# A change to a kernel

A Trainium2 kernel in raw Bass. Each change is traced through the code before it is run; then its result is given, and at the end why.

## The inputs

From the reference program:

~~~python
D_MODEL = 1024
BATCH = 1
SEQ = 256
DEPTH = 2
CHUNK = 64
N_A_LAYERS = DEPTH // 2
N_B_LAYERS = DEPTH - N_A_LAYERS
HEAD_DIM = 64
N_HEADS_A = D_MODEL // HEAD_DIM
N_HEADS_B = D_MODEL // HEAD_DIM
N_KV_HEADS_B = 4
GROUP_B = N_HEADS_B // N_KV_HEADS_B
WINDOW = 128
WINDOW_CHUNKS = WINDOW // CHUNK
Q_BLOCK = 128
D_FF = 2816
RMS_EPS = 1e-6
MACARON_WEIGHT = 0.5
N_NORMS = 6
kernel_name = "yoco_fox_swa_sink_macaron"
_drawn_inputs = setup_inputs
def setup_inputs(seed: int = 0) -> dict:
    key = jax.random.key(seed)
    ks = jax.random.split(key, 16)
    D, F = D_MODEL, D_FF
    hd_a = N_HEADS_A * HEAD_DIM
    hd_b = N_HEADS_B * HEAD_DIM
    kv_b = N_KV_HEADS_B * HEAD_DIM
    nrm = lambda k, shape, fan_in: jax.random.normal(k, shape, jnp.float32) * fan_in ** -0.5
    return {
        "x": jax.random.normal(ks[0], (BATCH, SEQ, D), jnp.float32),
        "ffn_w_gate": nrm(ks[1], (DEPTH, 2, D, F), D),
        "ffn_w_up": nrm(ks[2], (DEPTH, 2, D, F), D),
        "ffn_w_down": nrm(ks[3], (DEPTH, 2, F, D), F),
        "norm_g": 1.0 + 0.05 * jax.random.normal(ks[4], (DEPTH, N_NORMS, D), jnp.float32),
        "a_w_in": nrm(ks[5], (N_A_LAYERS, D, 3 * hd_a + N_HEADS_A), D),
        "a_b_f": jax.random.uniform(ks[6], (N_A_LAYERS, N_HEADS_A), jnp.float32, 1.0, 6.0),
        "a_w_o": nrm(ks[7], (N_A_LAYERS, hd_a, D), hd_a),
        "kv_norm_g": 1.0 + 0.05 * jax.random.normal(ks[8], (D,), jnp.float32),
        "b_w_kv": nrm(ks[9], (D, 2 * kv_b), D),
        "b_w_q": nrm(ks[10], (N_B_LAYERS, D, hd_b), D),
        "b_sinks": 0.5 * jax.random.normal(ks[11], (N_B_LAYERS, N_HEADS_B), jnp.float32),
        "b_w_o": nrm(ks[12], (N_B_LAYERS, hd_b, D), hd_b),
    }
def setup_inputs(seed=0):
    import zlib
    import numpy as np
    out = dict(_drawn_inputs(seed))
    spreads = {}
    factors = {}
    for name, (base, spread) in spreads.items():
        noise = np.random.default_rng([zlib.crc32(name.encode()), seed]).standard_normal(out[name].shape)
        drawn = base * np.exp(spread * noise) if base else spread * noise
        out[name] = __import__('jax').numpy.asarray(drawn.astype(out[name].dtype))
    for name, factor in factors.items():
        out[name] = (out[name] * factor).astype(out[name].dtype)
    return out
~~~

## The kernel

This version passes the check below. Parts that the changes do not touch are left out, as marked.

~~~python
from contextlib import ExitStack
import numpy as np
import concourse.bass as bass
from concourse import mybir
F32 = mybir.dt.float32
F32R = mybir.dt.float32r
ALU = mybir.AluOpType
ACT = mybir.ActivationFunctionType
AX = mybir.AxisListType
P = 128
NB = 2
D = 1024
DC = D // P
F = 2816
FC = 256
STEPS = F // FC
DH = 64
H = D // DH
PAIRS = H // 2
KVH = 4
COLS = 512
RING = 3
DMAS = 2
EPS = 1e-6
SEG = 3 * P
MASKED = -1.0e38
FAR = 1.0e38
GAINS = 3
GU = (0, 1)
HT = 2
Y = 4
SC = (0, 1)
PTB = (2, 3)
OT = 4
CB = 6
V0_BANKS = (2, 3)
FIRST_ROWS = (5, 6)
Q1_BANKS = (7, 6)
ROWS = (5, 7)
def constants():
    k, s = np.arange(P)[:, None], np.arange(P)[None, :]
    ident = np.eye(P)
    tri = k <= s
    diag = np.where(s <= k, 0.0, MASKED)
    causal = np.concatenate([diag, np.zeros((P, P)), diag], 1)
    q0, q1, keys = k, k + P, np.arange(2 * P)[None, :]
    def band(q, key):
        near = (key // 64 <= q // 64) & (key // 64 >= q // 64 - 1)
        return np.where(near, np.abs(q - key), FAR)
    dist = np.concatenate([band(q0, keys[:, :P]), band(q1, keys)], 1)
    return np.concatenate([ident, tri, np.ones((P, P)), causal, dist], 1).astype(np.float32)
def trunk(nc, x_in, w_gate, w_up, w_down, norm_g, a_w_in, a_b_f, a_w_o, kv_norm_g, b_w_kv, b_w_q,
          b_sinks, b_w_o, tables, out):
    ctx = ExitStack()
    with ctx:
        def sb(name, shape, dt=F32):
            return ctx.enter_context(nc.sbuf_tensor(name, shape, dt))
        def sem(name):
            return ctx.enter_context(nc.semaphore(name))
# ... lines 60 to 71 left out
        ht_last_lo = sb("ht_last_lo", [P, 2, NB * P], F32R)
        zeros = sb("zeros", [P, COLS], F32R)
        rows = sb("rows", [P, NB, COLS])
        silu = rows[:, 0, :].rearrange("p (t f) -> p t f", t=NB)
# ... lines 76 to 81 left out
        decay = sb("decay", [P, 2, SEG])
        table = sb("table", [P, 3 * P + 2 * SEG])
        ident, tri, ones = table[:, 0:P], table[:, P:2 * P], table[:, 2 * P:3 * P]
        tri_ones = table[:, P:3 * P]
        causal, dist = table[:, 3 * P:3 * P + SEG], table[:, 3 * P + SEG:]
        wf_raw = sb("wf_raw", [P, DC, H])
        wf_hi = sb("wf_hi", [P, DC, P], F32R)
        wf_lo = sb("wf_lo", [P, DC, P], F32R)
        f_rows = sb("f_rows", [H, NB * P])
        fz = sb("fz", [P, 4, NB, H])
        logf = sb("logf", [P, NB, H])
        c_tok = sb("c_tok", [P, NB, H])
        c_t = sb("c_t", [H, NB * P])
        bf = sb("bf", [P, H])
        sinks = sb("sinks", [P, H])
        half_power = sb("half_power", [P, 1])
        unread = sb("unread", [P, 8])
        ss_y = sb("ss_y", [P, NB, 2])
        ss_x = sb("ss_x", [P, NB])
        r_y = sb("r_y", [P, NB])
        r_x = sb("r_x", [P, NB])
        r_tmp = sb("r_tmp", [P, 2, NB])
        mx = sb("mx", [P, 2, 2, NB])
        neg_mx = sb("neg_mx", [P, 2, 2, NB])
        sums = sb("sums", [P, 2, 2, NB])
# ... lines 107 to 109 left out
        ps = ctx.enter_context(nc.psum_tensor("ps", [P, 8, 512], F32))
        raw_landed = [sem(f"raw_landed{i}") for i in range(RING)]
        hi_ready, lo_ready, unit_used = sem("hi_ready"), sem("lo_ready"), sem("unit_used")
        hi_half_ready, lo_half_ready = sem("hi_half_ready"), sem("lo_half_ready")
        x_landed = [sem(f"x_landed{t}") for t in range(NB)]
        gain_landed = [sem(f"gain_landed{i}") for i in range(GAINS)]
        ident_landed, table_landed, small_landed = sem("ident_landed"), sem("table_landed"), sem("small_landed")
        out_done = sem("out_done")
        zeros_ready, wf_hi_ready, wf_ready = sem("zeros_ready"), sem("wf_hi_ready"), sem("wf_ready")
        pool_step, dve_step, act_step = sem("pool_step"), sem("dve_step"), sem("act_step")
        sq_y_ready, r_y_ready, sq_x_ready, r_x_ready = (sem("sq_y_ready"), sem("r_y_ready"), sem("sq_x_ready"),
                                                        sem("r_x_ready"))
        x_ready, xg_ready, xt_raw = sem("x_ready"), sem("xg_ready"), sem("xt_raw")
        xt_hi_ready, xt_ready = sem("xt_hi_ready"), sem("xt_ready")
        gu0_ready, silu_ready, hid_ready, ht_raw = (sem("gu0_ready"), sem("silu_ready"), sem("hid_ready"),
                                                    sem("ht_raw"))
        ht_hi_ready, ht_ready, y0_ready = sem("ht_hi_ready"), sem("ht_ready"), sem("y0_ready")
        f_raw, f_rows_ready, f_t_raw, fz_ready, fe_ready = (sem("f_raw"), sem("f_rows_ready"), sem("f_t_raw"),
                                                            sem("fz_ready"), sem("fe_ready"))
        logf_ready, c_raw, c_ready = sem("logf_ready"), sem("c_raw"), sem("c_ready")
        rows_act, rows_dve, rows_t = sem("rows_act"), sem("rows_dve"), sem("rows_t")
        heads_act, heads_dve = sem("heads_act"), sem("heads_dve")
        cb_raw, decay_ready, sc_raw, logits_done = (sem("cb_raw"), sem("decay_ready"), sem("sc_raw"),
                                                    sem("logits_done"))
        neg_mx_ready, exp_ready, probs_ready = sem("neg_mx_ready"), sem("exp_ready"), sem("probs_ready")
        pt_raw, pt_ready, ot_raw, ot_hi_ready, ot_ready = (sem("pt_raw"), sem("pt_ready"), sem("ot_raw"),
                                                           sem("ot_hi_ready"), sem("ot_ready"))
        N_FFN, N_FOX, N_KV, N_SWA = 3 * STEPS, 16, 2, 8
        U_FFN0 = 0
        U_FOX = U_FFN0 + N_FFN
        U_FFN1 = U_FOX + N_FOX
        U_KV = U_FFN1 + N_FFN
        U_FFN2 = U_KV + N_KV
        U_SWA = U_FFN2 + N_FFN
        U_FFN3 = U_SWA + N_SWA
        U_FFN = [U_FFN0, U_FFN1, U_FFN2, U_FFN3]
        QK = [0, 4, 6, 10]
        V = [2, 8]
        F_OUT, S_OUT = 12, 4
        ROW_ORDER = ["qk0", "v0", "qk1", "qk2", "v1", "qk3", "kv", "q0", "q1"]
        TURN_ORDER = ["qk0", "qk1", "qk2", "qk3", "kv", "q0", "q1"]
        FFN_PREP = [0, 2, 4, 6]
        P_FOX, P_KV, P_SWA = 1, 3, 5
        VERSION = [0, 1, 2, 3, 3, 4, 5]
        GAIN_ROWS = [(0, 0), (0, 1), (0, 2), (0, 3), (0, 4), (0, 5), None, (1, 0), (1, 1), (1, 2), (1, 3), (1, 4),
                     (1, 5)]
        PRE = [0, 2, 4, 6, 7, 9, 11]
        POST = [1, 3, 5, 8, 10, 12]
        BOUNDARY = {1: 0, 2: 1, 3: 2, 5: 3, 6: 4}
        SUBLAYERS = len(POST)
        WEIGHT = [4.0, 1.0, 4.0, 4.0, 1.0, 4.0]
        QS = 2 * NB
        def made(order, name):
            return order.index(name) + 1
        def ot_bank(pair):
            last = pair % PAIRS - (PAIRS - 2)
            return OT if last < 0 else SC[last]
        def turn_banks(name):
            return PTB if name == "q0" else ROWS
        def looped(i):
            return not isinstance(i, int)
# ... lines 171 to 173 left out
            def load_gain(m):
                before = m - GAINS
                if before >= 0 and before in PRE:
                    sp.wait_ge(xg_ready, QS * (PRE.index(before) + 1))
                elif before >= 0:
                    sp.wait_ge(x_ready, QS * (POST.index(before) + 1))
                row = GAIN_ROWS[m]
                src = kv_norm_g if row is None else norm_g[row[0], row[1]]
                sp.dma_start(gains[:, m % GAINS, :], src.partition_broadcast(P)).then_inc(gain_landed[m % GAINS], 16)
            def load(u, pieces, i=0):
                if u >= RING or looped(i):
                    sp.wait_ge(lo_ready, u - RING + 1 + 3 * i)
                for dst, src in pieces:
                    sp.dma_start(dst, src).then_inc(raw_landed[u % RING], 16)
            def columns(u, w, cols, half):
                width = COLS // len(cols)
                load(u, [(w_raw[:, u % RING, :, n * width:(n + 1) * width],
                          w[half * 4 * P:(half + 1) * 4 * P, col:col + width].rearrange("(k p) n -> p k n", p=P))
                         for n, col in enumerate(cols)])
            def gate_up(u, l, j, half, step, i=0):
                rws = slice(half * 4 * P, (half + 1) * 4 * P)
                cols = bass.ds(step * FC, FC)
                load(u, [(w_raw[:, u % RING, :, n * FC:(n + 1) * FC],
                          w[l, j, rws, cols].rearrange("(k p) f -> p k f", p=P))
                         for n, w in enumerate((w_gate, w_up))], i)
            def down(u, l, j, step, i=0):
                load(u, [(w_raw[:, u % RING, 2 * n:2 * n + 2, :].rearrange("p a b -> p (a b)"),
                          w_down[l, j, bass.ds(step * FC + n * P, P), :]) for n in range(2)], i)
            def load_x(t):
                sp.dma_start(x[:, t, :], x_in[0, t * P:(t + 1) * P, :]).then_inc(x_landed[t], 16)
            def ffn(f, next_gains):
                l, j, u = f // 2, f % 2, U_FFN[f]
                gate_up(u, l, j, 0, 0)
                if f == 0:
                    load_x(1)
                gate_up(u + 1, l, j, 1, 0)
                gate_up(u + 2, l, j, 0, 1)
                gate_up(u + 3, l, j, 1, 1)
                down(u + 4, l, j, 0)
                for m in next_gains:
                    load_gain(m)
                with sp.Fori(1, STEPS - 1) as i:
                    gate_up(u + 2, l, j, 0, i + 1, i)
                    gate_up(u + 3, l, j, 1, i + 1, i)
                    down(u + 4, l, j, i, i)
                down(u + 32, l, j, STEPS - 1)
            def output_projection(u, w):
                for n in range(4):
                    col = COLS * (1 - n % 2)
                    columns(u + n, w, [col, col + COLS // 2], n // 2)
# ... lines 224 to 252 left out
        def _(pool):
            steps = [0]
            def chained(ins):
                steps[0] += 1
                ins.then_inc(pool_step, 1)
                pool.wait_ge(pool_step, steps[0])
            def reciprocal_rms(sums_of, dst, ready, n):
                t = n % NB
                chained(sums_of(r_tmp[:, n % 2, t:t + 1]))
                nc.gpsimd.tensor_tensor(dst[:, t:t + 1], r_tmp[:, n % 2, t:t + 1], half_power[:, :],
                                        ALU.pow).then_inc(ready, 1)
            def rms_y(b, t):
                pool.wait_ge(sq_y_ready, QS * b + 2 * t + 2)
                reciprocal_rms(lambda dst: nc.gpsimd.tensor_scalar(dst, ss_y[:, t, 0:1], ss_y[:, t, 1:2],
                                                                   WEIGHT[b] * EPS, ALU.add, ALU.add),
                               r_y, r_y_ready, NB * b + t)
            def rms_x(version, t):
                pool.wait_ge(sq_x_ready, NB * version + t + 1)
                reciprocal_rms(lambda dst: nc.gpsimd.tensor_scalar(dst, ss_x[:, t:t + 1], 1.0 / D, EPS, ALU.mult,
                                                                   ALU.add),
                               r_x, r_x_ready, NB * version + t)
            chained(nc.gpsimd.memset(half_power[:, :], -0.5))
            nc.gpsimd.memset(zeros[:, :].bitcast(F32), 0.0).then_inc(zeros_ready, 1)
            nc.gpsimd.memset(wf_hi[:, :, :].bitcast(F32), 0.0).then_inc(zeros_ready, 1)
            nc.gpsimd.memset(wf_lo[:, :, :].bitcast(F32), 0.0).then_inc(zeros_ready, 1)
            for v in range(SUBLAYERS + 1):
                for t in range(NB if v else 0):
# ... lines 280 to 283 left out
        def _(act):
            act.dma_start(table[:, 0:P], tables[:, 0:P]).then_inc(ident_landed, 16)
            tables_loaded = [0]
            def load_table(func):
                n = tables_loaded[0]
                tables_loaded[0] += 1
                nc.scalar.activation(unread[:, n:n + 1], half_power[:, :], func)
            def split(u, i=0):
                act.wait_ge(raw_landed[u % RING], DMAS * 16 * (u // RING + 1) + DMAS * 16 * i)
                if u >= RING or looped(i):
                    act.wait_ge(unit_used, u - RING + 1 + 3 * i)
                nc.scalar.activation(w_hi[:, u % RING], w_raw[:, u % RING], ACT.Copy).then_inc(hi_ready, 1)
            def split_in_halves(u):
                act.wait_ge(raw_landed[u], DMAS * 16)
                nc.scalar.activation(w_hi[:, u, 0:2], w_raw[:, u, 0:2], ACT.Copy).then_inc(hi_half_ready, 1)
                nc.scalar.activation(w_hi[:, u, 2:4], w_raw[:, u, 2:4], ACT.Copy).then_inc(hi_ready, 1)
            squared = []
            def square(src, dst, ready, value, scale=1.0):
                if squared:
                    act.wait_ge(*squared[-1])
                squared.append((ready, value))
                nc.scalar.activation(squares[:, 0:src.shape[-1]], src, ACT.Square, scale=scale,
                                     accum_out=dst).then_inc(ready, 1)
            def square_y(b, t, half):
                square(ps[:, Y + 2 * t + half, :], ss_y[:, t, half:half + 1], sq_y_ready,
                       QS * b + 2 * t + half + 1, scale=float(np.sqrt(WEIGHT[b] / D)))
            def square_x(version):
                for t in range(NB):
                    if version == 0:
                        act.wait_ge(x_landed[t], 16)
                    else:
                        act.wait_ge(x_ready, QS * (version - 1) + 2 * t + 2)
                    square(x[:, t, :], ss_x[:, t:t + 1], sq_x_ready, NB * version + t + 1)
            def xt_part(k, t, half):
                n = 2 * t + half
                act.wait_ge(xt_raw, QS * k + n + 1)
                nc.scalar.activation(xt_hi[:, k % 2, 4 * half:4 * half + 4, t * P:(t + 1) * P],
                                     ps[:, n, :].rearrange("p (c t) -> p c t", t=P),
                                     ACT.Copy).then_inc(xt_hi_ready, 1)
            def boundary(b, last_unit, k):
                act.wait_ge(y0_ready, b + 1)
                square_y(b, 0, 0)
                square_y(b, 0, 1)
                if k is not None:
                    split(last_unit + 2)
                    xt_part(k, 0, 0)
                act.wait_ge(unit_used, last_unit + 1)
                square_y(b, 1, 0)
                if k is not None:
                    xt_part(k, 0, 1)
                square_y(b, 1, 1)
                if k is not None:
                    split(last_unit + 3)
                    xt_part(k, 1, 0)
                    xt_part(k, 1, 1)
                    square_x(VERSION[k])
            def silu_step(f, u, n, i=0, first=False):
                for t in range(NB):
                    if t == 0:
                        act.wait_ge(gu0_ready, n + 1 + i)
                    else:
                        act.wait_ge(unit_used, u + 1 + 3 * i)
                    if first:
                        act.wait_ge(r_x_ready, NB * VERSION[FFN_PREP[f]] + t + 1)
                    if n > 0 or looped(i):
                        act.wait_ge(hid_ready, NB * (n + i) - NB + t + 1)
                    nc.scalar.activation(silu[:, t, :], ps[:, GU[t], 0:FC], ACT.Silu,
                                         scale=r_x[:, t:t + 1]).then_inc(silu_ready, 1)
            def ht_part(n, i=0, dst=ht_hi):
                act.wait_ge(ht_raw, n + 1 + i)
                nc.scalar.activation(dst[:, :, :], ps[:, HT, :].rearrange("p (c t) -> p c t", c=2),
                                     ACT.Copy).then_inc(ht_hi_ready, 1)
            def ffn(f):
                u, n = U_FFN[f], STEPS * f
                silu_step(f, u + 1, n, first=True)
                split(u + 3)
                ht_part(n)
                split(u + 4)
                with act.Fori(1, STEPS - 1) as i:
                    split(u + 2, i)
                    silu_step(f, u, n, i)
                    split(u + 3, i)
                    ht_part(n, i)
                    split(u + 4, i)
                split(u + 32)
                silu_step(f, u + 30, n + STEPS - 1)
                if f < 3:
                    split(u + 33)
                ht_part(n + STEPS - 1, dst=ht_last_hi)
            def rows_out(last_unit, dst, bank=ROWS[0]):
                act.wait_ge(unit_used, last_unit + 1)
                act.wait_ge(r_x_ready, NB * VERSION[P_FOX if last_unit < U_FFN1 else P_SWA] + NB)
                nc.scalar.activation(dst, ps[:, bank, :], ACT.Copy, scale=r_x[:, 0:1]).then_inc(rows_act, 1)
            def heads_out(name, dst, scale):
                act.wait_ge(rows_t, made(TURN_ORDER, name))
                nc.scalar.activation(dst, ps[:, turn_banks(name)[0], :].rearrange("p (c t) -> p c t", c=2), ACT.Copy,
                                     scale=scale).then_inc(heads_act, 1)
            def exps(pair):
                b, s, windowed = pair % 2, pair % 3, pair >= PAIRS
                act.wait_ge(neg_mx_ready, pair + 1)
                for j in range(2):
                    for t, cols in enumerate((slice(0, P), slice(P, SEG))):
                        last = nc.scalar.activation(probs[:, s, j, cols], probs[:, s, j, cols], ACT.Exp,
                                                    bias=neg_mx[:, b, j, t:t + 1], accum_out=sums[:, b, j, t:t + 1])
                if windowed:
                    last = nc.scalar.activation(sink_e[:, b], sink_d[:, b], ACT.Exp)
                last.then_inc(exp_ready, 1)
            def probs_t_out(pair):
                act.wait_ge(pt_raw, pair + 1)
                if pair >= 2:
                    act.wait_ge(ot_raw, pair - 1)
                for j in range(2):
                    last = nc.scalar.activation(probs_t[:, pair % 2, j, :], ps[:, PTB[j], 0:SEG], ACT.Copy)
                last.then_inc(pt_ready, 1)
            def ot_part(pair):
                act.wait_ge(ot_raw, pair + 1)
                nc.scalar.activation(xt_hi[:, 0, pair % PAIRS, :], ps[:, ot_bank(pair), 0:NB * P], ACT.Copy)\
                  .then_inc(ot_hi_ready, 1)
            def qk_rows_out(g):
                rows_out(U_FOX + QK[g] + 1, rows[:, 0, :], bank=(ROWS if g else FIRST_ROWS)[0])
            def q_out(g):
                heads_out(f"qk{g}", q_t[:, 2 * g:2 * g + 2, :], DH ** -0.5)
# ... lines 406 to 412 left out
            split_in_halves(1)
            square_x(0)
            split(2)
            act.dma_start(table[:, P:], tables[:, P:]).then_inc(table_landed, 16)
            act.dma_start(wf_raw[:, :, :], a_w_in[0, :, 3 * D:3 * D + H].rearrange("(k p) h -> p k h", p=P))\
               .then_inc(small_landed, 16)
            act.dma_start(bf[:, :], a_b_f[0].partition_broadcast(P)).then_inc(small_landed, 16)
            act.dma_start(sinks[:, :], b_sinks[0].partition_broadcast(P)).then_inc(small_landed, 16)
            ffn(0)
            U = U_FOX
            act.wait_ge(small_landed, 48)
            act.wait_ge(zeros_ready, 3)
            nc.scalar.activation(wf_hi[:, :, 0:H], wf_raw[:, :, :], ACT.Copy).then_inc(wf_hi_ready, 1)
            boundary(0, U - 1, P_FOX)
            qk_rows_out(0)
            split(U + 3)
            act.wait_ge(f_raw, 1)
            nc.scalar.activation(f_rows[:, :], ps[0:H, 0, 0:NB * P], ACT.Copy).then_inc(f_rows_ready, 1)
            q_out(0)
            split(U + 4)
            act.wait_ge(fz_ready, 1)
            nc.scalar.activation(fz[:, 2], fz[:, 1], ACT.Exp).then_inc(act_step, 1)
            act.wait_ge(act_step, 1)
            nc.scalar.activation(fz[:, 3], fz[:, 2], ACT.Ln, bias=1.0).then_inc(fe_ready, 1)
            split(U + 5)
            act.wait_ge(c_raw, 1)
            nc.scalar.activation(c_t[:, :], ps[0:H, 1, 0:NB * P], ACT.Copy)
            nc.scalar.activation(c_tok[:, :, :], ps[:, 1, NB * P:NB * P + NB * H].rearrange("p (t h) -> p t h", h=H),
                                 ACT.Copy).then_inc(c_ready, 1)
            load_table(ACT.Exp)
            rows_out(U + V[0] + 1, v_rows[:, 0, 0:COLS], bank=V0_BANKS[0])
            split(U + 6)
            exps(0)
            probs_t_out(0)
            split(U + 7)
            exps(1)
            qk_rows_out(1)
            ot_part(0)
            q_out(1)
# ... lines 452 to 505 left out
            U = U_SWA
# ... lines 507 to 536 left out
        def _(dve):
            steps = [0]
            def chained(ins):
                steps[0] += 1
                ins.then_inc(dve_step, 1)
                dve.wait_ge(dve_step, steps[0])
            def split(u, i=0):
                dve.wait_ge(hi_ready, u + 1 + 3 * i)
                nc.vector.tensor_tensor(w_lo[:, u % RING], w_raw[:, u % RING], w_hi[:, u % RING].bitcast(F32),
                                        ALU.subtract).then_inc(lo_ready, 1)
            def split_half(u, n):
                part = (slice(None), u % RING, slice(2 * n, 2 * n + 2))
                if n == 0 and u < 2:
                    dve.wait_ge(hi_half_ready, u + 1)
                else:
                    dve.wait_ge(hi_ready, u + 1)
                nc.vector.tensor_tensor(w_lo[part], w_raw[part], w_hi[part].bitcast(F32),
                                        ALU.subtract).then_inc(lo_ready if n else lo_half_ready, 1)
            def gain(m, half):
                dve.wait_ge(gain_landed[m % GAINS], 16 * (m // GAINS + 1))
                return gains[:, m % GAINS, half * COLS:(half + 1) * COLS]
            def pregain(k, t, half):
                cols = slice(half * COLS, (half + 1) * COLS)
                nc.vector.tensor_tensor(xg[:, t, cols], x[:, t, cols], gain(PRE[k], half), ALU.mult)\
                  .then_inc(xg_ready, 1)
            def output_times_gain(b, t, half):
                dve.wait_ge(sq_y_ready, QS * b + 2 * t + half + 1)
                steps[0] += 1
                nc.vector.tensor_tensor(xg[:, t, half * COLS:(half + 1) * COLS], ps[:, Y + 2 * t + half, :],
                                        gain(POST[b], half), ALU.mult).then_inc(dve_step, 1)
                return steps[0]
            def residual(b, t, half, step):
                cols = slice(half * COLS, (half + 1) * COLS)
                dve.wait_ge(r_y_ready, NB * b + t + 1)
                dve.wait_ge(dve_step, step)
                nc.vector.scalar_tensor_tensor(out=x[:, t, cols], in0=xg[:, t, cols], scalar=r_y[:, t:t + 1],
                                               in1=x[:, t, cols], op0=ALU.mult, op1=ALU.add).then_inc(x_ready, 1)
            def next_gain(b, k, t, half):
                dve.wait_ge(x_ready, QS * b + 2 * t + half + 1)
                pregain(k, t, half)
            def xt_part(k, t, half):
                n = 2 * t + half
                dve.wait_ge(xt_hi_ready, QS * k + n + 1)
                cols = (slice(None), k % 2, slice(4 * half, 4 * half + 4), slice(t * P, (t + 1) * P))
                nc.vector.tensor_tensor(xt_lo[cols], ps[:, n, :].rearrange("p (c t) -> p c t", t=P),
                                        xt_hi[cols].bitcast(F32), ALU.subtract).then_inc(xt_ready, 1)
            def boundary(b, last_unit, k):
                scaled = [output_times_gain(b, 0, half) for half in range(2)]
                for half in range(2):
                    residual(b, 0, half, scaled[half])
                    next_gain(b, k, 0, half)
                xt_part(k, 0, 0)
                scaled = [output_times_gain(b, 1, 0)]
                xt_part(k, 0, 1)
                split_half(last_unit + 2, 0)
                residual(b, 1, 0, scaled[0])
                next_gain(b, k, 1, 0)
                split_half(last_unit + 2, 1)
                xt_part(k, 1, 0)
                scaled.append(output_times_gain(b, 1, 1))
                residual(b, 1, 1, scaled[1])
                next_gain(b, k, 1, 1)
                xt_part(k, 1, 1)
            def hid_step(n, i=0):
                for t in range(NB):
                    dve.wait_ge(silu_ready, NB * n + t + 1 + NB * i)
                    if n > 0 or looped(i):
                        dve.wait_ge(ht_raw, n + i)
                    nc.vector.scalar_tensor_tensor(out=hid[:, t, :], in0=ps[:, GU[t], FC:2 * FC],
                                                   scalar=r_x[:, t:t + 1], in1=silu[:, t, :], op0=ALU.mult,
                                                   op1=ALU.mult).then_inc(hid_ready, 1)
            def ht_part(n, i=0, hi=ht_hi, lo=ht_lo):
                dve.wait_ge(ht_hi_ready, n + 1 + i)
                nc.vector.tensor_tensor(lo[:, :, :], ps[:, HT, :].rearrange("p (c t) -> p c t", c=2),
                                        hi[:, :, :].bitcast(F32), ALU.subtract).then_inc(ht_ready, 1)
            def ffn(f):
                u, n = U_FFN[f], STEPS * f
                hid_step(n)
                split(u + 3)
                ht_part(n)
                split(u + 4)
                with dve.Fori(1, STEPS - 1) as i:
                    split(u + 2, i)
                    hid_step(n, i)
                    split(u + 3, i)
                    ht_part(n, i)
                    split(u + 4, i)
                split(u + 32)
                hid_step(n + STEPS - 1)
                ht_part(n + STEPS - 1, hi=ht_last_hi, lo=ht_last_lo)
                if f < 3:
                    split(u + 33)
            def rows_out(last_unit, dst, bank=ROWS[1]):
                dve.wait_ge(unit_used, last_unit + 1)
                dve.wait_ge(r_x_ready, NB * VERSION[P_FOX if last_unit < U_FFN1 else P_SWA] + NB)
                nc.vector.tensor_scalar(dst, ps[:, bank, :], r_x[:, 1:2], None, ALU.mult).then_inc(rows_dve, 1)
            def heads_out(name, dst, scale):
                dve.wait_ge(rows_t, made(TURN_ORDER, name))
                nc.vector.tensor_scalar(dst, ps[:, turn_banks(name)[1], :].rearrange("p (c t) -> p c t", c=2), scale, None,
                                        ALU.mult).then_inc(heads_dve, 1)
            def logits(pair):
                p, b, s, windowed = pair % PAIRS, pair % 2, pair % 3, pair >= PAIRS
                if not windowed:
                    dve.wait_ge(cb_raw, p + 1)
                    spread = ps[:, CB, :].rearrange("p (h s) -> p h s", h=2)
                    for cols, src in ((slice(0, P), slice(0, P)), (slice(P, SEG), slice(0, 2 * P))):
                        width = cols.stop - cols.start
                        last = nc.vector.scalar_tensor_tensor(
                            out=decay[:, :, cols], in0=spread[:, :, src], scalar=-1.0,
                            in1=causal[:, cols].unsqueeze(1).to_broadcast([P, 2, width]), op0=ALU.mult, op1=ALU.add)
                    last.then_inc(decay_ready, 1)
                    dve.wait_ge(decay_ready, p + 1)
                dve.wait_ge(sc_raw, pair + 1)
                if pair >= 3:
                    dve.wait_ge(pt_raw, pair - 2)
                for j in range(2):
                    h = 2 * p + j
                    if windowed:
                        slope = float(np.float32(2.0) ** np.float32(-8.0 * (h + 1) / H))
                        last = nc.vector.scalar_tensor_tensor(out=probs[:, s, j, :], in0=dist, scalar=-slope,
                                                              in1=ps[:, SC[j], 0:SEG], op0=ALU.mult, op1=ALU.add)
                    else:
                        for t, cols in enumerate((slice(0, P), slice(P, SEG))):
                            last = nc.vector.scalar_tensor_tensor(
                                out=probs[:, s, j, cols], in0=ps[:, SC[j], cols], scalar=c_tok[:, t, h:h + 1],
                                in1=decay[:, j, cols], op0=ALU.add, op1=ALU.add)
                last.then_inc(logits_done, 1)
                dve.wait_ge(logits_done, pair + 1)
                nc.vector.reduce_max(mx[:, b, :, 0], probs[:, s, :, 0:P], AX.X)
                chained(nc.vector.reduce_max(mx[:, b, :, 1], probs[:, s, :, P:SEG], AX.X))
                if windowed:
                    sink = sinks[:, 2 * p:2 * p + 2].unsqueeze(2).to_broadcast([P, 2, NB])
                    chained(nc.vector.tensor_tensor(mx[:, b], mx[:, b], sink, ALU.max))
                    nc.vector.tensor_tensor(sink_d[:, b], sink, mx[:, b], ALU.subtract)
                nc.vector.tensor_scalar(neg_mx[:, b], mx[:, b], -1.0, None, ALU.mult).then_inc(neg_mx_ready, 1)
            def normalise(pair):
                b, s = pair % 2, pair % 3
                dve.wait_ge(exp_ready, pair + 1)
                if pair >= PAIRS:
                    chained(nc.vector.tensor_tensor(sums[:, b], sums[:, b], sink_e[:, b], ALU.add))
                chained(nc.vector.reciprocal(recip[:, b], sums[:, b]))
                for j in range(2):
                    for t, cols in enumerate((slice(0, P), slice(P, SEG))):
                        last = nc.vector.tensor_scalar(probs[:, s, j, cols], probs[:, s, j, cols],
                                                       recip[:, b, j, t:t + 1], None, ALU.mult)
                last.then_inc(probs_ready, 1)
            def ot_part(pair):
                dve.wait_ge(ot_hi_ready, pair + 1)
                nc.vector.tensor_tensor(xt_lo[:, 0, pair % PAIRS, :], ps[:, ot_bank(pair), 0:NB * P],
                                        xt_hi[:, 0, pair % PAIRS, :].bitcast(F32), ALU.subtract).then_inc(ot_ready, 1)
            def qk_rows_out(g):
                rows_out(U_FOX + QK[g] + 1, rows[:, 1, :], bank=(ROWS if g else FIRST_ROWS)[1])
            def k_out(g):
                heads_out(f"qk{g}", k_t[:, 2 * g:2 * g + 2, :], 1.0)
# ... lines 691 to 705 left out
            U = U_FOX
            dve.wait_ge(wf_hi_ready, 1)
            dve.wait_ge(table_landed, 16)
            nc.vector.tensor_tensor(wf_lo[:, :, 0:H], wf_raw[:, :, :], wf_hi[:, :, 0:H].bitcast(F32),
                                    ALU.subtract).then_inc(wf_ready, 1)
            boundary(0, U - 1, P_FOX)
            split(U + 2)
# ... lines 713 to 716 left out
            f_tok = ps[:, 1, 0:NB * H].rearrange("p (t h) -> p t h", h=H)
            for t in range(NB):
                last = nc.vector.scalar_tensor_tensor(out=fz[:, 0, t, :], in0=f_tok[:, t, :], scalar=r_x[:, t:t + 1],
                                                      in1=bf[:, :], op0=ALU.mult, op1=ALU.add)
            chained(last)
            chained(nc.vector.scalar_tensor_tensor(out=fz[:, 1], in0=fz[:, 0], scalar=-1.0, in1=fz[:, 0],
                                                   op0=ALU.mult, op1=ALU.min))
            nc.vector.tensor_scalar(fz[:, 0], fz[:, 0], 0.0, None, ALU.min).then_inc(fz_ready, 1)
            split(U + 4)
            dve.wait_ge(fe_ready, 1)
            nc.vector.tensor_tensor(logf[:, :, :], fz[:, 0], fz[:, 3], ALU.subtract).then_inc(logf_ready, 1)
            split(U + 5)
            rows_out(U + V[0] + 1, v_rows[:, 1, 0:COLS], bank=V0_BANKS[1])
            logits(0)
            split(U + 6)
            normalise(0)
            logits(1)
            split(U + 7)
            qk_rows_out(1)
            normalise(1)
            ot_part(0)
            k_out(1)
            logits(2)
            split(U + 8)
            normalise(2)
# ... lines 742 to 798 left out
            U = U_SWA
# ... lines 800 to 837 left out
        def _(pe):
            def transpose_x(k, t, half):
                pe.wait_ge(xg_ready, QS * k + 2 * t + half + 1)
                for c in range(4):
                    last = nc.tensor.transpose(ps[:, 2 * t + half, c * P:(c + 1) * P],
                                               xg[:, t, (4 * half + c) * P:(4 * half + c + 1) * P], ident)
                last.then_inc(xt_raw, 1)
            def half_unit(u, t, parity, half, bank, chunks=range(4)):
                slot = u % RING
                for k in chunks:
                    left = (slice(None), parity, 4 * half + k, slice(t * P, (t + 1) * P))
                    start, stop = half == 0 and k == 0, half == 1 and k == 3
                    nc.tensor.matmul(ps[:, bank, :], xt_hi[left], w_hi[:, slot, k, :], start=start, stop=False)
                    nc.tensor.matmul(ps[:, bank, :], xt_hi[left], w_lo[:, slot, k, :], start=False, stop=False)
                    last = nc.tensor.matmul(ps[:, bank, :], xt_lo[left], w_hi[:, slot, k, :], start=False, stop=stop)
                return last
            def unit(u, parity, half, banks, block0_done=None, i=0):
                pe.wait_ge(lo_ready, u + 1 + 3 * i)
                last = half_unit(u, 0, parity, half, banks[0])
                if block0_done is not None:
                    last.then_inc(block0_done, 1)
                half_unit(u, 1, parity, half, banks[1]).then_inc(unit_used, 1)
# ... lines 860 to 871 left out
            def block1_of_first_unit(k, u, parity, bank):
                pe.wait_ge(xt_ready, QS * k + 3)
                half_unit(u, 1, parity, 0, bank, range(2))
                if k > 0:
                    transpose_x(k, 1, 1)
                half_unit(u, 1, parity, 0, bank, range(2, 4)).then_inc(unit_used, 1)
            def first_units(k, u, parity, banks, block0_done=None):
                if k > 0:
                    last = block0_of_first_units(k, u, parity, banks[0])
                else:
                    for t in range(NB):
                        for half in range(2):
                            transpose_x(k, t, half)
                    pe.wait_ge(xt_ready, 2)
                    for half in range(2):
                        pe.wait_ge(lo_half_ready, half + 1)
                        half_unit(u + half, 0, parity, half, banks[0], range(2))
                        pe.wait_ge(lo_ready, u + half + 1)
                        last = half_unit(u + half, 0, parity, half, banks[0], range(2, 4))
                if block0_done is not None:
                    last.then_inc(block0_done, 1)
                block1_of_first_unit(k, u, parity, banks[1])
                pe.wait_ge(xt_ready, QS * k + 4)
                half_unit(u + 1, 1, parity, 1, banks[1]).then_inc(unit_used, 1)
            def keys_values_and_first_units(u):
                k = P_KV
# ... lines 898 to 905 left out
                half_unit(u, 0, 0, 0, GU[0])
                pe.wait_ge(xt_ready, QS * (k + 1) + 2)
                pe.wait_ge(lo_ready, u + 2)
                half_unit(u + 1, 0, 0, 1, GU[0], range(2))
                transpose_x(k + 1, 1, 0)
                transpose_x(k + 1, 1, 1)
                half_unit(u + 1, 0, 0, 1, GU[0], range(2, 4)).then_inc(gu0_ready, 1)
                for half in range(2):
                    pe.wait_ge(xt_ready, QS * (k + 1) + half + 3)
                    half_unit(u + half, 1, 0, half, GU[1]).then_inc(unit_used, 1)
                turn("kv")
                heads_done("kv")
            def clear_y():
                for bank in range(Y, Y + 4):
                    nc.tensor.matmul(ps[:, bank, :], zeros[:, 0:P], zeros[:, :], start=True, stop=False,
                                     skip_group_check=True)
            def transpose_h(n, i=0):
                for t in range(NB):
                    pe.wait_ge(hid_ready, NB * n + t + 1 + NB * i)
                    for c in range(2):
                        last = nc.tensor.transpose(ps[:, HT, (2 * c + t) * P:(2 * c + t + 1) * P],
                                                   hid[:, t, c * P:(c + 1) * P], ident)
                last.then_inc(ht_raw, 1)
            def down_part(u, t, c, hi=ht_hi, lo=ht_lo, stop=False):
                slot, tokens = u % RING, slice(t * P, (t + 1) * P)
                for left, w in ((hi, w_hi), (hi, w_lo), (lo, w_hi)):
                    for half in range(2):
                        last = nc.tensor.matmul(ps[:, Y + 2 * t + half, :], left[:, c, tokens],
                                                w[:, slot, 2 * c + half, :], start=False,
                                                stop=stop and left is lo, skip_group_check=True)
                return last
            def down(u, n, i=0):
                pe.wait_ge(ht_ready, n + 1 + i)
                pe.wait_ge(lo_ready, u + 1 + 3 * i)
                for t in range(NB):
                    for c in range(2):
                        last = down_part(u, t, c)
                last.then_inc(unit_used, 1)
            def ffn(f):
                u, n, k = U_FFN[f], STEPS * f, FFN_PREP[f]
                if k == P_KV + 1:
                    keys_values_and_first_units(u)
                else:
                    first_units(k, u, 0, GU, block0_done=gu0_ready)
                clear_y()
                with pe.Fori(0, STEPS - 2) as i:
                    transpose_h(n, i)
                    unit(u + 2, 0, 0, GU, i=i)
                    unit(u + 3, 0, 1, GU, block0_done=gu0_ready, i=i)
                    down(u + 4, n, i=i)
                n += STEPS - 2
                transpose_h(n)
                unit(u + 29, 0, 0, GU)
                unit(u + 30, 0, 1, GU, block0_done=gu0_ready)
                pe.wait_ge(ht_ready, n + 1)
                pe.wait_ge(lo_ready, u + 32)
                down_part(u + 31, 0, 0)
                down_part(u + 31, 0, 1)
                transpose_h(n + 1)
                down_part(u + 31, 1, 0)
                pe.wait_ge(ht_ready, n + 2)
                pe.wait_ge(lo_ready, u + 33)
                down_part(u + 32, 0, 0, ht_last_hi, ht_last_lo)
                down_part(u + 32, 0, 1, ht_last_hi, ht_last_lo, stop=True).then_inc(y0_ready, 1)
                down_part(u + 31, 1, 1).then_inc(unit_used, 1)
                down_part(u + 32, 1, 0, ht_last_hi, ht_last_lo)
                down_part(u + 32, 1, 1, ht_last_hi, ht_last_lo, stop=True).then_inc(unit_used, 1)
            def rows_done(name):
                pe.wait_ge(rows_act, made(ROW_ORDER, name))
                pe.wait_ge(rows_dve, made(ROW_ORDER, name))
            def heads_done(name):
                pe.wait_ge(heads_act, made(TURN_ORDER, name))
                pe.wait_ge(heads_dve, made(TURN_ORDER, name))
            def turn(name):
                rows_done(name)
                for c in range(4):
                    for t in range(NB):
                        at = ((c % 2) * 2 + t) * P
                        last = nc.tensor.transpose(ps[:, turn_banks(name)[c // 2], at:at + P], rows[:, t, c * P:(c + 1) * P],
                                                   ident)
                last.then_inc(rows_t, 1)
            def forget_gates():
                pe.wait_ge(wf_ready, 1)
                for c in range(DC):
                    for left, right in ((wf_hi, xt_hi), (wf_hi, xt_lo), (wf_lo, xt_hi)):
                        last = nc.tensor.matmul(ps[:, 0, 0:NB * P], left[:, c, :], right[:, P_FOX % 2, c, :],
                                                start=c == 0 and left is wf_hi and right is xt_hi,
                                                stop=c == DC - 1 and left is wf_lo)
                last.then_inc(f_raw, 1)
            def forget_tokens():
                pe.wait_ge(f_rows_ready, 1)
                for t in range(NB):
                    last = nc.tensor.transpose(ps[:, 1, t * H:(t + 1) * H], f_rows[:, t * P:(t + 1) * P],
                                               ident[0:H, 0:H])
                last.then_inc(f_t_raw, 1)
            def forget_sums():
                pe.wait_ge(logf_ready, 1)
                nc.tensor.matmul(ps[0:H, 1, 0:NB * P], logf[:, 0, :], tri_ones, start=True, stop=False)
                nc.tensor.matmul(ps[0:H, 1, P:NB * P], logf[:, 1, :], tri, start=False, stop=True)
                c = ps[:, 1, NB * P:NB * P + NB * H]
                nc.tensor.matmul(c[:, 0:H], tri, logf[:, 0, :], start=True, stop=True)
                nc.tensor.matmul(c[:, H:2 * H], ones, logf[:, 0, :], start=True, stop=False)
                nc.tensor.matmul(c[:, H:2 * H], tri, logf[:, 1, :], start=False, stop=True).then_inc(c_raw, 1)
            def scores(pair):
                p, windowed = pair % PAIRS, pair >= PAIRS
                if not windowed:
                    if p:
                        pe.wait_ge(decay_ready, p)
                    for j in range(2):
                        h = 2 * p + j
                        last = nc.tensor.matmul(ps[:, CB, j * NB * P:(j + 1) * NB * P],
                                                ident[0:H, h:h + 1].to_broadcast([H, P]), c_t[:, :], start=True,
                                                stop=True)
                    last.then_inc(cb_raw, 1)
                if pair == PAIRS + 4:
                    heads_done("q1")
                if pair:
                    pe.wait_ge(logits_done, pair)
                for j in range(2):
                    heads = slice(j * DH, (j + 1) * DH)
                    keys = k_t[heads, p // 2 if windowed else p, :]
                    nc.tensor.matmul(ps[:, SC[j], 0:P], q_t[heads, p, 0:P], keys[:, 0:P], start=True, stop=True)
                    last = nc.tensor.matmul(ps[:, SC[j], P:SEG], q_t[heads, p, P:NB * P], keys, start=True, stop=True)
                last.then_inc(sc_raw, 1)
            def transpose_probs(pair):
                pe.wait_ge(probs_ready, pair + 1)
                if pair:
                    pe.wait_ge(pt_ready, pair)
                for j in range(2):
                    for n in range(3):
                        last = nc.tensor.transpose(ps[:, PTB[j], n * P:(n + 1) * P],
                                                   probs[:, pair % 3, j, n * P:(n + 1) * P], ident)
                last.then_inc(pt_raw, 1)
            def values(pair):
# ... lines 1040 to 1045 left out
                for j in range(2):
# ... lines 1047 to 1049 left out
                    pt = probs_t[:, pair % 2, j, :]
                    nc.tensor.matmul(o, v[:, 0, :], pt[:, 0:2 * P], start=True, stop=False)
                    last = nc.tensor.matmul(o[:, P:2 * P], v[:, 1, :], pt[:, 2 * P:SEG], start=False, stop=True)
                last.then_inc(ot_raw, 1)
            def out_part(u, n, t, pairs_done, chunks=range(4)):
                pe.wait_ge(lo_ready, u + n + 1)
                last = PAIRS - 2 if n == 1 and t == 0 else 4 * (n // 2) + chunks[-1] + 1
                pe.wait_ge(ot_ready, pairs_done + last)
                return half_unit(u + n, t, 0, n // 2, Y + 2 * t + 1 - n % 2, chunks)
            def output_rest(u, pairs_done, done=0):
                out_part(u, 2, 0, pairs_done, range(done, 3))
                values(pairs_done + PAIRS - 1)
                out_part(u, 3, 0, pairs_done, range(3))
                out_part(u, 2, 0, pairs_done, range(3, 4))
                out_part(u, 3, 0, pairs_done, range(3, 4)).then_inc(y0_ready, 1)
                out_part(u, 2, 1, pairs_done, range(done, 4)).then_inc(unit_used, 1)
                out_part(u, 3, 1, pairs_done).then_inc(unit_used, 1)
            pe.wait_ge(ident_landed, 16)
            pe.wait_ge(zeros_ready, 3)
            ffn(0)
            pe.wait_ge(table_landed, 16)
            U = U_FOX
            first_units(P_FOX, U + QK[0], 1, FIRST_ROWS)
            forget_gates()
            turn("qk0")
            forget_tokens()
            unit(U + V[0], 1, 0, V0_BANKS)
            forget_sums()
            unit(U + V[0] + 1, 1, 1, V0_BANKS)
            pe.wait_ge(c_ready, 1)
            heads_done("qk0")
            scores(0)
            unit(U + QK[1], 1, 0, ROWS)
            scores(1)
            rows_done("v0")
            transpose_probs(0)
            unit(U + QK[1] + 1, 1, 1, ROWS)
            values(0)
            turn("qk1")
            transpose_probs(1)
            heads_done("qk1")
            scores(2)
            unit(U + QK[2], 1, 0, ROWS)
# ... lines 1093 to 1128 left out
            U = U_SWA
# ... lines 1130 to 1168 left out
_INS = ["x", "ffn_w_gate", "ffn_w_up", "ffn_w_down", "norm_g", "a_w_in", "a_b_f", "a_w_o", "kv_norm_g", "b_w_kv",
        "b_w_q", "b_sinks", "b_w_o"]
_OUTS = [((1, NB * P, D), "float32")]
def kernel(**inputs):
# ... lines 1173 to 1178 left out
    for name in [*_INS, "tables"]:
        a = _np.ascontiguousarray(constants() if name == "tables" else inputs[name])
        arrays[f"in_{name}_dram"] = a
        args.append(nc.dram_tensor(f"in_{name}_dram", a.shape, _mybir.dt.from_np(a.dtype), kind="ExternalInput").ap())
    for i, (shape, dtype) in enumerate(_OUTS):
        dt = _mybir.dt.from_np(_np.dtype(dtype))
        args.append(nc.dram_tensor(f"out_{i}_dram", shape, dt, kind="ExternalOutput").ap())
# ... lines 1186 to 1189 left out
~~~

## The check

Each version is built for the chip and then run in the instruction-level simulator with its race detector on. The run must end, and the outputs must be finite and agree with the reference within bounds. A version can fail by a data race, a semaphore race, a deadlock, NaN or inf, wrong values, a read of memory that it has not written, or a refusal by the build. The simulator fills memory that was never written with NaN and refuses most reads of bytes that still belong to an earlier tile.

## Change 1, to the kernel above

~~~diff
--- before.py
+++ after.py
@@ -91,7 +91,9 @@
         fz = sb("fz", [P, 4, NB, H])
         logf = sb("logf", [P, NB, H])
         c_tok = sb("c_tok", [P, NB, H])
-        c_t = sb("c_t", [H, NB * P])
+        c_hi = sb("c_hi", [H, NB * P], F32R)
+        c_lo = sb("c_lo", [H, NB * P], F32R)
+        pick = sb("pick", [H, H], F32R)
         bf = sb("bf", [P, H])
         sinks = sb("sinks", [P, H])
         half_power = sb("half_power", [P, 1])
@@ -124,6 +126,7 @@
         gu0_ready, silu_ready, hid_ready, ht_raw = (sem("gu0_ready"), sem("silu_ready"), sem("hid_ready"),
                                                     sem("ht_raw"))
         ht_hi_ready, ht_ready, y0_ready = sem("ht_hi_ready"), sem("ht_ready"), sem("y0_ready")
+        c_lo_ready = sem("c_lo_ready")
         f_raw, f_rows_ready, f_t_raw, fz_ready, fe_ready = (sem("f_raw"), sem("f_rows_ready"), sem("f_t_raw"),
                                                             sem("fz_ready"), sem("fe_ready"))
         logf_ready, c_raw, c_ready = sem("logf_ready"), sem("c_raw"), sem("c_ready")
@@ -422,6 +425,7 @@
             U = U_FOX
             act.wait_ge(small_landed, 48)
             act.wait_ge(zeros_ready, 3)
+            nc.scalar.activation(pick[:, :], ident[0:H, 0:H], ACT.Copy)
             nc.scalar.activation(wf_hi[:, :, 0:H], wf_raw[:, :, :], ACT.Copy).then_inc(wf_hi_ready, 1)
             boundary(0, U - 1, P_FOX)
             qk_rows_out(0)
@@ -436,7 +440,7 @@
             nc.scalar.activation(fz[:, 3], fz[:, 2], ACT.Ln, bias=1.0).then_inc(fe_ready, 1)
             split(U + 5)
             act.wait_ge(c_raw, 1)
-            nc.scalar.activation(c_t[:, :], ps[0:H, 1, 0:NB * P], ACT.Copy)
+            nc.scalar.activation(c_hi[:, :], ps[0:H, 1, 0:NB * P], ACT.Copy)
             nc.scalar.activation(c_tok[:, :, :], ps[:, 1, NB * P:NB * P + NB * H].rearrange("p (t h) -> p t h", h=H),
                                  ACT.Copy).then_inc(c_ready, 1)
             load_table(ACT.Exp)
@@ -726,6 +730,9 @@
             dve.wait_ge(fe_ready, 1)
             nc.vector.tensor_tensor(logf[:, :, :], fz[:, 0], fz[:, 3], ALU.subtract).then_inc(logf_ready, 1)
             split(U + 5)
+            dve.wait_ge(c_ready, 1)
+            nc.vector.tensor_tensor(c_lo[:, :], ps[0:H, 1, 0:NB * P], c_hi[:, :].bitcast(F32),
+                                    ALU.subtract).then_inc(c_lo_ready, 1)
             rows_out(U + V[0] + 1, v_rows[:, 1, 0:COLS], bank=V0_BANKS[1])
             logits(0)
             split(U + 6)
@@ -882,6 +889,8 @@
                     for t in range(NB):
                         for half in range(2):
                             transpose_x(k, t, half)
+                        if t == 0:
+                            keep_clock(6)
                     pe.wait_ge(xt_ready, 2)
                     for half in range(2):
                         pe.wait_ge(lo_half_ready, half + 1)
@@ -915,6 +924,9 @@
                     half_unit(u + half, 1, 0, half, GU[1]).then_inc(unit_used, 1)
                 turn("kv")
                 heads_done("kv")
+            def keep_clock(matmuls):
+                for _ in range(matmuls):
+                    nc.tensor.matmul(ps[:, Y, :], zeros[:, 0:P], zeros[:, :], start=True, stop=True)
             def clear_y():
                 for bank in range(Y, Y + 4):
                     nc.tensor.matmul(ps[:, bank, :], zeros[:, 0:P], zeros[:, :], start=True, stop=False,
@@ -1013,9 +1025,10 @@
                         pe.wait_ge(decay_ready, p)
                     for j in range(2):
                         h = 2 * p + j
-                        last = nc.tensor.matmul(ps[:, CB, j * NB * P:(j + 1) * NB * P],
-                                                ident[0:H, h:h + 1].to_broadcast([H, P]), c_t[:, :], start=True,
-                                                stop=True)
+                        for part in (c_hi, c_lo):
+                            last = nc.tensor.matmul(ps[:, CB, j * NB * P:(j + 1) * NB * P],
+                                                    pick[:, h:h + 1].to_broadcast([H, P]), part[:, :],
+                                                    start=part is c_hi, stop=part is c_lo)
                     last.then_inc(cb_raw, 1)
                 if pair == PAIRS + 4:
                     heads_done("q1")
@@ -1064,8 +1077,9 @@
                 out_part(u, 3, 0, pairs_done, range(3, 4)).then_inc(y0_ready, 1)
                 out_part(u, 2, 1, pairs_done, range(done, 4)).then_inc(unit_used, 1)
                 out_part(u, 3, 1, pairs_done).then_inc(unit_used, 1)
+            pe.wait_ge(zeros_ready, 1)
+            keep_clock(10)
             pe.wait_ge(ident_landed, 16)
-            pe.wait_ge(zeros_ready, 3)
             ffn(0)
             pe.wait_ge(table_landed, 16)
             U = U_FOX
@@ -1077,6 +1091,7 @@
             forget_sums()
             unit(U + V[0] + 1, 1, 1, V0_BANKS)
             pe.wait_ge(c_ready, 1)
+            pe.wait_ge(c_lo_ready, 1)
             heads_done("qk0")
             scores(0)
             unit(U + QK[1], 1, 0, ROWS)
~~~

### Trace

1. Hunks in order.
   - `c_t` (F32, [16, 256]) becomes `c_hi`, `c_lo` (F32R, [16, 256]) and `pick` (F32R, [16, 16]).
   - Semaphore `c_lo_ready` is new.
   - ACT copies `ident[0:H, 0:H]` into `pick` ahead of the `wf_hi` copy.
   - The ACT copy out of bank 1 now lands in `c_hi`.
   - DVE waits for `c_ready`, writes `c_lo` from bank 1 and `c_hi`, and increments `c_lo_ready`.
   - `first_units` with k = 0 calls `keep_clock(6)` after the two transposes of t = 0.
   - `keep_clock` is defined: zero matmuls into bank `Y` = 4.
   - `scores` uses two F32R matmuls per head into bank `CB` = 6.
   - PE starts with `zeros_ready` >= 1 and `keep_clock(10)`, and its wait for 3 goes.
   - PE also waits for `c_lo_ready` before `scores(0)`.

2. Space: 1024 bytes per partition become 1024 + 1024 + 64, a growth of 1088. Several allocations lie in lines left out, so no total can be formed, and the growth is small.

3. Does ACT read `ident` before its DMA lands? ACT issues `table[:, 0:P]` with `ident_landed`, and no ACT wait on that semaphore is printed. The copy into `pick` stands after `ffn(0)`, however. There `silu_step` waits `gu0_ready` >= 1, which a PE matmul raises after `pe.wait_ge(ident_landed, 16)`. The path DMA, PE wait, matmul, ACT wait orders the bytes. The second table DMA writes columns from P on, outside `ident`.

4. Who guarantees `pick` and `c_hi` to PE? Neither write has its own increment. On ACT, `c_ready` sits on the `c_tok` copy, which follows both, and the Trainium skill's PSUM page calls the ScalarE queue strict FIFO. PE's `pe.wait_ge(c_ready, 1)` precedes `scores(0)`, and DVE's wait for the same value precedes its read of `c_hi`. The `c_tok` copy follows the `c_hi` copy directly, so its completion covers the earlier write.

5. Bank 1 and the new DVE read. `forget_sums` writes it and ends with `c_raw`; ACT reads it and raises `c_ready` after its second read; DVE reads it only then, so ACT and DVE do not overlap. What does PE write meanwhile? `unit(U + V[0] + 1, 1, 1, V0_BANKS)` goes to banks 2 and 3. The next write to bank 1 is `scores(0)`, with `SC` = (0, 1), and it is behind `pe.wait_ge(c_lo_ready, 1)`. ACT's following `rows_out` reads bank 2, and DVE's reads bank 3 after the subtraction. No collision is left on bank 1.

6. Can the added DVE wait close a cycle? DVE has already issued `logf_ready` and `split(U + 5)`.
   - PE: unit U+2 needs `lo_ready` U+3, then `forget_sums` needs `logf_ready`; both come earlier on DVE.
   - ACT: before waiting on `c_raw`, `split(U + 5)` needs `unit_used` >= U+3, which unit U+2 supplies before `forget_sums`.
   - DVE's own `split(U + 5)` needs only `hi_ready` U+6 from that ACT split.

   Then ACT raises `c_ready`, DVE raises `c_lo_ready`, and PE goes on. Unit U+3 on PE needs `lo_ready` U+4, from DVE's `split(U + 3)` region (its line is in the part left out, but the split precedes `split(U + 4)`). The chain is acyclic.

7. `scores` flags, pair 0. For j = 0: `c_hi` with start=True over columns 0..255 of bank 6, then `c_lo` with start=False, stop=True, which adds. For j = 1: start=True clears the bits of the whole bank, but the first group is already finished and its data stay; then `c_lo` adds on columns 256..511. The clear therefore costs no partial sum. For pair 1, `decay_ready` >= 1 holds PE until DVE has read bank 6; pair 7 waits for 7. `cb_raw` is raised once per pair, on the last `c_lo` matmul. `part is c_hi` compares the same handles as the tuple holds.

8. Operands and values. All three operands are F32R and written as F32R by ACT or DVE, K is 16 and N is 256, and the output of 256 fp32 columns fits one bank. The stationary operand broadcasts one column with step 0, as it did in F32; whether F32R forbids that the Trainium skill does not say, and nothing printed refuses it. `pick` holds exact ones and zeros. `c_hi` plus `c_lo` carries the value with the residue of its rounding, the scheme that the weights use. The subtraction has one PSUM input and one SBUF input, both from partition 0.

9. Is `zeros_ready` >= 1 enough for `keep_clock(10)`? The Pool order is `zeros`, `wf_hi`, `wf_lo`, each with +1. A Q7 core starts the next instruction only after its share of the previous one, and an instruction completes when all eight cores have finished, so the first increment must be that of `zeros`. No other engine raises this semaphore, so a different increment cannot satisfy the wait first.

10. Did the removed wait for 3 protect anything else? PE reads `wf_hi` and `wf_lo` in `forget_gates` after `wf_ready`. That is raised by DVE after `wf_hi_ready`, which ACT raises after its own `act.wait_ge(zeros_ready, 3)`. The zero columns 16..127 of both arrays are covered transitively.

11. The 16 clock matmuls write bank 4 with start and stop set. Transposes at k = 0 use banks 0..3 and the GU units banks 0 and 1. `clear_y` later restarts banks 4..7 with start=True before any `down_part`, and ACT's and DVE's first reads of bank 4 wait for values after `y0_ready`. MATMULs complete in program order, so the zeros cannot land late. `keep_clock` is defined in the same function before it is called, and it raises no semaphore.

12. Weighing: no fault was found. The riskiest new access is DVE's read of bank 1 next to PE's `scores(0)` into banks 0 and 1; `pe.wait_ge(c_lo_ready, 1)` closes it. What remains is an unseen builder rule on a step-0 F32R stationary operand. The forecast is that the version passes.

Verdict before the run: it passes the check (chance of passing: 85 in 100).

### Result

The version passed the check.

## Why change 1 passed

A near version failed with a data race:

~~~text
PsumBankConflict: PSUM bank conflict (core 0): DVE READ(ps) and the earlier Activation READ(ps) both use PSUM bank 1, partitions 0-31, and nothing orders them: the earlier instruction is Activation instruction #105 and engine DVE is only synchronized with Activation instructions through #104.
Prior Instruction I-692 : ACT Activation out=[dt.float32@c_tok_set:[[32, 128], [1, 32]]] in=[dt.float32@ps_set+768:[[4096, 128], [1, 32]], 0, 1, 0] func=ActivationFunctionType.Copy  update:S[c_ready]++1
[cut]
~~~

From that version to this one:

~~~diff
--- before.py
+++ after.py
@@ -127,5 +127,5 @@
                                                     sem("ht_raw"))
         ht_hi_ready, ht_ready, y0_ready = sem("ht_hi_ready"), sem("ht_ready"), sem("y0_ready")
-        c_hi_ready, c_lo_ready = sem("c_hi_ready"), sem("c_lo_ready")
+        c_lo_ready = sem("c_lo_ready")
         f_raw, f_rows_ready, f_t_raw, fz_ready, fe_ready = (sem("f_raw"), sem("f_rows_ready"), sem("f_t_raw"),
                                                             sem("fz_ready"), sem("fe_ready"))
@@ -441,5 +441,5 @@
             split(U + 5)
             act.wait_ge(c_raw, 1)
-            nc.scalar.activation(c_hi[:, :], ps[0:H, 1, 0:NB * P], ACT.Copy).then_inc(c_hi_ready, 1)
+            nc.scalar.activation(c_hi[:, :], ps[0:H, 1, 0:NB * P], ACT.Copy)
             nc.scalar.activation(c_tok[:, :, :], ps[:, 1, NB * P:NB * P + NB * H].rearrange("p (t h) -> p t h", h=H),
                                  ACT.Copy).then_inc(c_ready, 1)
@@ -731,5 +731,5 @@
             nc.vector.tensor_tensor(logf[:, :, :], fz[:, 0], fz[:, 3], ALU.subtract).then_inc(logf_ready, 1)
             split(U + 5)
-            dve.wait_ge(c_hi_ready, 1)
+            dve.wait_ge(c_ready, 1)
             nc.vector.tensor_tensor(c_lo[:, :], ps[0:H, 1, 0:NB * P], c_hi[:, :].bitcast(F32),
                                     ALU.subtract).then_inc(c_lo_ready, 1)
@@ -891,5 +891,5 @@
                             transpose_x(k, t, half)
                         if t == 0:
-                            keep_clock(0)
+                            keep_clock(6)
                     pe.wait_ge(xt_ready, 2)
                     for half in range(2):
~~~

The place most likely to break is PSUM bank 1. After `c_raw`, ACT reads it twice: first `nc.scalar.activation(c_hi[:, :], ps[0:H, 1, 0:NB * P], ACT.Copy)`, then the `c_tok` copy from columns 256 to 287. The change adds a DVE read of the same bank for `c_lo`. Of the two ACT copies it needs the data of the first only, but the bank is shared with the second as well.

This version waits with `dve.wait_ge(c_ready, 1)`, and `c_ready` is raised by the `c_tok` copy, so both ACT reads are over before DVE starts. On the other side, `pe.wait_ge(c_lo_ready, 1)` keeps `scores(0)`, which writes bank 1 through `SC`, behind the DVE read.

The near version put the increment on the first copy (`c_hi_ready`) and let DVE wait for that. The data were then ready, but the `c_tok` copy could still be reading. The message names this pair: the prior instruction is the ACT Copy into `c_tok_set` with `S[c_ready]++1`, against a DVE READ of bank 1, partitions 0-31, with DVE synchronized only through the ACT instruction before it.

The rule comes from the message and from the Trainium skill's PSUM page: two engines on one bank and quadrant collide, read against read and disjoint columns included.

The trace in hindsight. The forecast was right. Step 5 decided it: "DVE reads it only then, so ACT and DVE do not overlap" is the order that the near version lacked. Step 12 ranked the PE side of bank 1 as riskiest; the near run shows the ACT side is what failed, and step 5 had closed that too.

Recounted: growth of 1088 bytes per partition, 16 added clock matmuls, bank columns 0..255 and 256..511, `zeros_ready` raised three times. All agree with the code.

Step 6 rested partly on a left-out `split(U + 3)` line. Steps 8 and 12 left a doubt about a step-0 F32R stationary operand; the pass settles it for the builder and the simulator, not for the chip.

To carry over. When a change adds a read of a PSUM bank by a second engine, check that its wait covers every access the first engine makes to that bank and quadrant, reads of other columns included, and not merely the instruction that produces its data.
